# A change to a kernel

A Trainium2 kernel in raw Bass. Each change is traced through the code before it is run; then its result is given, and at the end why.

## The inputs

From the reference program:

~~~python
D_MODEL = 1024
BATCH = 1
SEQ = 1024
DEPTH = 1
N_MEM = 256
HEAD_DIM = 64
MIX_WIDTH = D_MODEL
NSA_HEADS = (MIX_WIDTH // 2) // HEAD_DIM
NSA_KV_GROUPS = 2
NSA_HPG = NSA_HEADS // NSA_KV_GROUPS
NSA_WIDTH = NSA_HEADS * HEAD_DIM
NSA_KV_WIDTH = NSA_KV_GROUPS * HEAD_DIM
CMP_BLOCK = 32
CMP_STRIDE = 16
CMP_HIDDEN = 2 * HEAD_DIM
SEL_BLOCK = 64
SEL_TOPK = 8
WINDOW = 512
Q_BLOCK = 128
RET_HEADS = (MIX_WIDTH - NSA_WIDTH) // HEAD_DIM
RET_WIDTH = RET_HEADS * HEAD_DIM
RET_CHUNK = 128
ROPE_BASE = 10000.0
PROJ_WIDTH = NSA_WIDTH + 6 * NSA_KV_WIDTH + 3 * NSA_HEADS + 4 * RET_WIDTH
PROJ_SPLIT_POINTS = (NSA_WIDTH, NSA_WIDTH + 6 * NSA_KV_WIDTH,
                     NSA_WIDTH + 6 * NSA_KV_WIDTH + 3 * NSA_HEADS)
MEM_HEADS = 4
MEM_WIDTH = MEM_HEADS * HEAD_DIM
N_GROUPS = 4
EXPERTS_PER_GROUP = 8
N_EXPERTS = N_GROUPS * EXPERTS_PER_GROUP
TOP_K_IN_GROUP = 2
EXPERT_FF = D_MODEL // 4
MOE_BLOCK = 128
EPS = 1e-6
NEG_INF = -1e30
FORCE_SCORE = 1e9
~~~

The reference program's inputs, by name, type and shape:

~~~text
x: float32 [1, 1024, 1024]
mem: float32 [1, 256, 1024]
mix_norm: float32 [1, 1024]
w_in: float32 [1, 1024, 3352]
nsa_q_norm: float32 [1, 64]
nsa_kcmp_norm: float32 [1, 64]
nsa_ksel_norm: float32 [1, 64]
nsa_kwin_norm: float32 [1, 64]
cmp_pos_k: float32 [1, 32, 64]
cmp_pos_v: float32 [1, 32, 64]
cmp_k_w1: float32 [1, 2048, 128]
cmp_k_w2: float32 [1, 128, 64]
cmp_v_w1: float32 [1, 2048, 128]
cmp_v_w2: float32 [1, 128, 64]
nsa_out_norm: float32 [1, 512]
ret_out_norm: float32 [1, 512]
w_out: float32 [1, 1024, 1024]
mem_x_norm: float32 [1, 1024]
mem_kv_norm: float32 [1, 1024]
mem_wq: float32 [1, 1024, 256]
mem_wkv: float32 [1, 1024, 512]
mem_q_norm: float32 [1, 64]
mem_k_norm: float32 [1, 64]
mem_wo: float32 [1, 256, 1024]
ffn_norm: float32 [1, 1024]
router_group_w: float32 [1, 1024, 4]
router_group_b: float32 [1, 4]
router_expert_w: float32 [1, 4, 1024, 8]
router_expert_b: float32 [1, 4, 8]
exp_w_gate: float32 [1, 32, 1024, 256]
exp_w_up: float32 [1, 32, 1024, 256]
exp_w_down: float32 [1, 32, 256, 1024]
~~~

## The kernel

This version passes the check below. Parts that the changes do not touch are left out, as marked.

~~~python
from contextlib import ExitStack
import numpy as np
import concourse.bass as bass
from concourse import mybir
F32 = mybir.dt.float32
F32R = mybir.dt.float32r
BF16 = mybir.dt.bfloat16
I32 = mybir.dt.int32
ALU = mybir.AluOpType
ACT = mybir.ActivationFunctionType
AX = mybir.AxisListType
P = 128
D = 1024
S = 1024
KT = D // P
NT = S // P
HD = 64
NH = 8
NG = 2
# ... lines 20 to 28 left out
NE = 32
EG = 8
# ... lines 31 to 36 left out
STEPS = 3
# ... lines 38 to 42 left out
TAKEN = -3e38
# ... lines 44 to 74 left out
def bc(ap, shape):
    return ap.to_broadcast(shape)
# ... lines 77 to 81 left out
def phase_project(nc, m, io):
    with ExitStack() as st:
        sem = phase_semaphores(nc, m)
        sb = lambda n, s, d=F32: st.enter_context(nc.sbuf_tensor(n, s, d))
        ps = lambda n: st.enter_context(nc.psum_tensor(n, [P, 512], F32))
# ... lines 87 to 99 left out
        kt = kd[:].rearrange("p b g a d -> p b g (a d)")
# ... lines 101 to 108 left out
        tp = [ps("tp0"), ps("tp1")]
# ... lines 110 to 129 left out
        with nc.Block() as block:
            @block.sync
            def _(sp):
# ... lines 133 to 155 left out
                for i in range(NT):
                    if i:
                        sp.wait_ge(s["evac"], 5 * i - 2)
# ... lines 159 to 165 left out
                    else:
# ... lines 167 to 175 left out
                        sp.wait_ge(s["evac"], 5 * NT - 2)
# ... lines 177 to 181 left out
            def _(act):
# ... lines 183 to 193 left out
                def evac(i, c):
                    act.wait_ge(s["proj"], 7 * i + c + 1)
                    n = CHUNKS[c][1]
                    src = inn[0] if c == RG else pj[c % 2]
                    nc.scalar.activation(raw[:, c, 0:n], src[:, 0:n], ACT.Copy, scale=xr[:]).then_inc(s["raw"], 1)
                def keep_q(i):
                    act.wait_ge(s["turned"], 5 * i + 3)
# ... lines 201 to 204 left out
                    nc.scalar.activation(qT[:], tp[0][:], ACT.Copy, scale=m.qgain[:]).then_inc(s["evac"], 1)
                    act.wait_ge(s["turned"], 5 * i + 4)
# ... lines 207 to 212 left out
                    nc.scalar.activation(kt[:, 0], tp[1][:, 256:512].rearrange("p (a q) -> p a q", a=2), ACT.Copy,
                                         scale=m.gcol[:, 1:2]).then_inc(s["evac"], 1)
                def keep_k(i):
                    act.wait_ge(s["turned"], 5 * i + 5)
                    nc.scalar.activation(kt[:, 1], tp[0][:, 0:256].rearrange("p (a q) -> p a q", a=2), ACT.Copy,
                                         scale=m.gcol[:, 2:3]).then_inc(s["evac"], 1)
                def body(i, last):
# ... lines 220 to 231 left out
                    act.wait_ge(s["turned"], 5 * i + 1)
                    nc.scalar.activation(rqT[:], tp[1][:].rearrange("p (k q) -> p k q", k=4),
                                         ACT.Copy).then_inc(s["evac"], 1)
                    evac(i, Q)
                    act.wait_ge(s["turned"], 5 * i + 2)
                    nc.scalar.activation(rkT[:], tp[0][:].rearrange("p (k q) -> p k q", k=4),
                                         ACT.Copy).then_inc(s["evac"], 1)
# ... lines 239 to 254 left out
            def _(pool):
# ... lines 256 to 264 left out
                def split(i):
                    pool.wait_ge(s["evac"], 5 * i + 5)
                    for b, t in enumerate((m.ksT, m.kwT)):
                        nc.gpsimd.tensor_copy(t[:, :, bass.ts(i, P)], kt[:, b]).then_inc(s["split"], 1)
                        pool.wait_ge(s["split"], 4 * i + 2 * b + 1)
                        nc.gpsimd.tensor_tensor(t[HD:P, :, bass.ts(i, P)], kt[HD:P, b], t[HD:P, :, bass.ts(i, P)],
                                                ALU.subtract).then_inc(s["split"], 1)
                        pool.wait_ge(s["split"], 4 * i + 2 * b + 2)
# ... lines 273 to 298 left out
            def _(dve):
                def rotate(done, src, dst, cos, sin, last_sem):
# ... lines 301 to 313 left out
                def body(i, last):
# ... lines 315 to 341 left out
                    if i:
                        dve.wait_ge(s["split"], 4 * i)
# ... lines 344 to 384 left out
            def _(pe):
                def turn(bank, pieces):
                    for k, p in enumerate(pieces):
                        last = nc.tensor.transpose(tp[bank][:, k * P:(k + 1) * P], p, m.c("ident"))
                    last.then_inc(s["turned"], 1)
# ... lines 390 to 403 left out
                def turn_q(i):
                    pe.wait_ge(s["qn"], 5 * i + 1)
                    pe.wait_ge(s["evac"], 5 * i + 2)
# ... lines 407 to 419 left out
                def turn_k(i):
                    pe.wait_ge(s["evac"], 5 * i + 3)
                    turn(0, [kd[:, 1, g].rearrange("p a d -> p (a d)") for g in range(NG)])
                def body(i):
# ... lines 424 to 435 left out
                    if i:
                        pe.wait_ge(s["evac"], 5 * i - 1)
# ... lines 438 to 440 left out
                    if i:
                        pe.wait_ge(s["evac"], 5 * i)
                    turn(0, [rk[:, k * P:(k + 1) * P] for k in range(4)])
                    project(i, KV1)
                    pe.wait_ge(s["evac"], 5 * i + 2)
# ... lines 446 to 473 left out
                pe.wait_ge(s["evac"], 5 * NT - 1)
# ... lines 475 to 507 left out
def phase_attend(nc, m, io):
    T = 2
    units = list(attention_units())
    before = list(m.taken)
    m.taken.clear()
    with ExitStack() as st:
        sem = phase_semaphores(nc, m)
        sb = lambda n, s, d=F32: st.enter_context(nc.sbuf_tensor(n, s, d))
# ... lines 516 to 548 left out
        mx, cden = [[sb(f"s{n}{b}", [P, NH]) for b in range(2)] for n in ("mx", "den")]
        imp, notsel = sb("simp", [P, NG, NSEL]), sb("snot", [P, NG, NSEL])
        top = sb("stop", [P, NG, 8])
        sc = m.bank
        tp = [st.enter_context(nc.psum_tensor(f"atp{b}", [P, 512], F32)) for b in range(2)]
# ... lines 554 to 607 left out
        with nc.Block() as block:
            @block.sync
            def _(sp):
# ... lines 611 to 623 left out
                sp.dma_start(m.middle[:], io["middle"]).then_inc(c["late_in"], 16)
# ... lines 625 to 656 left out
            def _(pe):
                def scores(u):
# ... lines 659 to 663 left out
                    if u == PER * m.first_sel:
                        pe.wait_ge(c["cast"], 3)
                        pe.wait_ge(c["nevac"], len(chosen))
                        pe.wait_ge(c["kept"], NT)
                    if u >= 2:
                        pe.wait_ge(s["expd"], u - 1)
# ... lines 670 to 688 left out
                def turn(u):
                    pe.wait_ge(s["expd"], u + 1)
                    for j, (k, n) in enumerate(pieces[u]):
                        f = first_piece[u] + j
                        if f >= 2:
                            pe.wait_ge((s["evac0"], s["evac1"])[f % 2], f // 2)
                        for b in range(n):
                            last = nc.tensor.transpose(tp[f % 2][:, b * P:(b + 1) * P],
                                                       probs[u % 2][:, (k + b) * P:(k + b + 1) * P], m.c("ident"))
                        last.then_inc(s["turned"], 1)
# ... lines 699 to 749 left out
                def turn_compressed():
# ... lines 751 to 755 left out
                    last.then_inc(c["turned"], 1)
                def turn_memory_keys():
                    pe.wait_ge(c["kready"], 1)
                    pe.wait_ge(c["kept"], 1)
# ... lines 760 to 783 left out
                def turn_compressed_probs(k):
# ... lines 785 to 787 left out
                    else:
                        pe.wait_ge(c["kept"], k)
# ... lines 790 to 852 left out
            def evacuate(eng, copy, u, parity, sem_):
                h, at = units[u][2], u // NH
                for j, (k, n) in enumerate(pieces[u]):
                    f = first_piece[u] + j
                    if f % 2 == parity:
                        eng.wait_ge(s["turned"], f + 1)
# ... lines 859 to 862 left out
                        copy(place(at, k, n)[:, :, h, :],
                             tp[f % 2][:, 0:n * P].rearrange("p (k q) -> p k q", k=n)).then_inc(sem_, 1)
            @block.scalar
            def _(act):
                def softmax(u):
                    p, i, h, branch, _, n = units[u]
                    act.wait_ge(s["nmax"], u + 1)
                    if u >= 2:
                        act.wait_ge(s["turned"], first_piece[u - 1])
                    if u % PER == 0 and p >= 2:
                        act.wait_ge(s["weighed"], p - 1)
                    nc.scalar.activation(probs_view(u), score_view(u), ACT.Exp,
                                         bias=nmax[:, u % 4:u % 4 + 1],
                                         accum_out=den[p % 2][:, branch * NH + h:branch * NH + h + 1]
                                                 ).then_inc(s["expd"], 1)
# ... lines 878 to 899 left out
                def compressed_keys():
                    act.wait_ge(c["turned"], 1)
# ... lines 902 to 919 left out
                for u in range(SLOTS_USED):
# ... lines 921 to 945 left out
                    if k is not None:
                        act.wait_ge(c["below"], k + 1)
                        nc.scalar.activation(csc[k % 2], csc[k % 2], ACT.Exp).then_inc(c["expd"], 1)
# ... lines 949 to 959 left out
                    if k is not None:
                        act.wait_ge(c["outed"], k + 1)
                        nc.scalar.activation(gcmp[CHOICE[k]], K1, ACT.Copy).then_inc(c["kept"], 1)
            @block.gpsimd
            def _(pool):
                def split(p):
                    pool.wait_ge(s["q_in"], 64 * p)
                    pool.wait_ge(s["qsplit"], 2 * p)
                    if p >= 2:
                        pool.wait_ge(s["scored"], PER * (p - 1))
                    q = qT[:].rearrange("p a b q -> p (a b) q")
                    nc.gpsimd.tensor_copy(qhi[p % 2][:], q).then_inc(s["qsplit"], 1)
                    pool.wait_ge(s["qsplit"], 2 * p + 1)
                    nc.gpsimd.tensor_tensor(qlo[p % 2][:], q, qhi[p % 2][:], ALU.subtract).then_inc(s["qsplit"], 1)
                def root(out_, in_, n, ready, done):
                    pool.wait_ge(*ready)
                    nc.gpsimd.tensor_tensor(out_, in_, n, ALU.pow).then_inc(done, 1)
                pool.wait_ge(s["qsplit"], 2)
                for u in range(SLOTS_USED):
# ... lines 979 to 987 left out
                    if u == 5:
                        pool.wait_ge(c["late_in"], 16)
# ... lines 990 to 1009 left out
                    if k is not None:
                        i = CHOICE[k]
                        pool.wait_ge(c["kept"], k + 1)
# ... lines 1013 to 1019 left out
            def _(dve):
                done = Chain(dve, s["chain"])
                def maximum(u):
                    n = units[u][5]
                    dve.wait_ge(s["scored"], u + 1)
                    nc.vector.tensor_reduce(nmax[:, u % 4:u % 4 + 1], score_view(u),
                                            AX.XY if n == 5 else AX.X, ALU.max, negate=True).then_inc(s["nmax"], 1)
                def weigh(j):
# ... lines 1028 to 1030 left out
                    if branch == 0:
                        dve.wait_ge(s["expd"], PER * (p + 1))
# ... lines 1033 to 1123 left out
                def total(k):
                    dve.wait_ge(c["expd"], k + 1)
# ... lines 1126 to 1132 left out
                def choose(n):
# ... lines 1134 to 1146 left out
                    nc.vector.tensor_scalar(notsel[:], notsel[:], TAKEN, None, ALU.not_equal).then_inc(c["notsel"], 1)
# ... lines 1148 to 1187 left out
                        total(k)
                    n = chosen_at(u, 9)
                    if n is not None:
                        choose(n)
AGE = dict(A=0, B=2, C=3, D=4, E=5, F=6)
ORDER = "EFDCBA"
TURNS = dict(A=2, B=2, C=1, D=2, E=1, F=2)
def phase_mix(nc, m, io, out):
    steps = [[(X, st - AGE[X]) for X in ORDER if 0 <= st - AGE[X] < NT] for st in range(NT + AGE["F"])]
    use, f = {}, 0
    for step in steps:
# ... lines 1199 to 1204 stand in the diff
        sem = phase_semaphores(nc, m)
        sb = lambda n, s, d=F32: st.enter_context(nc.sbuf_tensor(n, s, d))
        others = sb("x1", [P, NT - 1, ROW])
        row = lambda t: others[:, t - 1, :] if t else m.row0
        x1 = lambda t: row(t)[:, 0:D]
        root = lambda t: row(t)[:, D:D + 1]
        ps = lambda n, w=512: st.enter_context(nc.psum_tensor(n, [P, w], F32))
        o = [m.first[:, 0, :], sb("xo1", [P, D])[:]]
        t1, t2, out7 = [m.tail[:, k * 512:(k + 1) * 512] for k in range(3)]
        gx = sb("xgx", [P, D])
        wr = sb("xwr", [P, KT, 36])
        br = sb("xbr", [P, 36])
# ... lines 1217 to 1223 stand in the diff
        ssA, msA, rsA, ssE, msE = [sb("x" + n, [P, 1]) for n in "ssA msA rsA ssE msE".split()]
        sc = ps("xsc", 1024)
        tp = [ps("xtp0"), ps("xtp1")]
        pj = [ps("xpj0"), ps("xpj1")]
# ... lines 1228 to 1234 stand in the diff
        xv = io["x"].rearrange("(t p) d -> t p d", p=P)
        rv = m.x_d.rearrange("(t p) d -> t p d", p=P)
        nc.clear_and_free_semaphores(before)
        def loaded(t):
            return (o_in[t % 2], 32 * ((t + 1) // 2)) if t else (m.first_in, 32)
        with nc.Block() as block:
            @block.sync
            def _(sp):
                def load(t):
                    if t >= 2:
                        sp.wait_ge(s["turned"], use["A", t - 2] + 2)
# ... lines 1246 to 1253 left out
                sp.dma_start(m.late[:], io["late"]).then_inc(s["late_in"], 16)
                sp.dma_start(m.gainT[:], io["g_ffnT"]).then_inc(s["late_in"], 16)
                sp.wait_ge(s["o7"], 1)
                sp.dma_start(ocv[NT - 1, :, 0:512], out7).then_inc(s["o7out"], 16)
                for step in range(1, len(steps)):
                    if step == NT - 1:
                        sp.wait_ge(s["o7out"], 16)
                    if 1 < step < NT:
                        load(step)
                    if step in (2, 3):
                        load_expert(sp, m, io, (step - 2) * EG, step - 2)
                    t = step - AGE["E"]
                    if 0 <= t < NT:
                        sp.wait_ge(s["x2"], 2 * t + 2)
                        sp.wait_ge(s["rsE"], t + 1)
                        sp.wait_ge(s["cleared"], 2)
                        sp.dma_start(rv[t], row(t)).then_inc(s["kept"], 16)
                        sp.dma_start(av[t], x1(t)).then_inc(s["kept"], 16)
                    if step == NT - 1 + AGE["E"]:
                        sp.wait_ge(s["mmA"], 2 * NT)
                        load_expert(sp, m, io, 2 * EG, 2)
                        sp.wait_ge(s["mmE"], 2 * NT)
                        load_expert(sp, m, io, 3 * EG, 3)
                sp.wait_ge(s["kept"], 32 * NT)
# ... lines 1278 to 1284 stand in the diff
                               D=lambda k: pr[:].rearrange("p h c -> p (h c)")[:, k * P:(k + 1) * P],
                               E=lambda k: om[:, k * P:(k + 1) * P], F=lambda k: x1(t)[:, k * P:(k + 1) * P])[X]
                    if X == "A":
# ... lines 1288 to 1295 stand in the diff
                            last = nc.tensor.transpose(tp[(f + j) % 2][:, k * P:(k + 1) * P], src(4 * j + k),
# ... lines 1297 to 1306 stand in the diff
                    if X not in "ABF":
                        pe.wait_ge(s["evac"], use[X, t] + TURNS[X])
                    if X in "AE":
                        first, second = (t, max(0, t - AGE["E"] + 1)) if X == "A" else (min(NT, t + AGE["E"]), t)
                        w, kt = (m.w_out, KT) if X == "A" else (m.wo, 2)
                        if X == "E":
                            pe.wait_ge(m.wo_in, 16)
                        for half in range(2):
                            if first:
                                pe.wait_ge(s["x1"], 2 * first - 1 + half)
                            if second:
                                pe.wait_ge(s["x2"], 2 * second - 1 + half)
                            dense(X, t, pj[half][:], lambda k: w[:, k, 512 * half:512 * half + 512], 512, kt)
                    elif X == "B":
                        f_before = max(0, t + AGE["B"] - AGE["F"] + 1)
                        pe.wait_ge(m.wq_in, 16)
                        if t:
                            pe.wait_ge(s["qraw"], t)
                        if f_before:
                            pe.wait_ge(s["lg"], min(NT, f_before))
                        dense(X, t, qb[:, 0:256], lambda k: m.wq[:, k, :], 256, KT)
                    elif X == "F":
                        pe.wait_ge(s["w_in"], 48)
                        b_before = min(NT, t + AGE["F"] - AGE["B"])
                        pe.wait_ge(s["qraw"], b_before)
                        if t:
                            pe.wait_ge(s["lg"], t)
                        dense(X, t, qb[:, 0:36], lambda k: wr[:, k, :], 36, KT)
                    elif X == "C":
                        if t:
                            pe.wait_ge(s["expd"], MH * t)
                        for a in range(2):
                            last = nc.tensor.matmul(sc[:, a * 512:(a + 1) * 512], turned_to[X][:, a, :],
                                                    m.kmT[:, a].rearrange("p a c -> p (a c)"), start=True, stop=True)
                        last.then_inc(s["mmC"], 1)
                    elif X == "D":
                        if t:
                            pe.wait_ge(s["om"], t)
                        for h in range(MH):
                            for k in range(2):
                                last = nc.tensor.matmul(ov[:, h * HD:(h + 1) * HD], turned_to[X][:, 2 * h + k, :],
# ... lines 1348 to 1364 stand in the diff
                        act.wait_ge(sm, n * t)
                    for j in range(TURNS[X]):
                        act.wait_ge(s["turned"], f + j + 1)
                        if X == "F":
                            act.wait_ge(s["late_in"], 32)
                            for c in range(4 * j, 4 * j + 4):
                                last = nc.scalar.activation(turned_to[X][:, c, :], tp[(f + j) % 2][:, c % 4 * P:c % 4 * P + P],
                                                            ACT.Copy, scale=m.gainT[:, c:c + 1])
                            last.then_inc(s["evac"], 1)
                            continue
                        k = 4 if TURNS[X] == 2 else 2
                        nc.scalar.activation(turned_to[X][:, 4 * j:4 * j + k, :],
                                             tp[(f + j) % 2][:, 0:k * P].rearrange("p (k q) -> p k q", k=k), ACT.Copy,
                                             scale=m.mqgain[:] if X == "C" else 1.0).then_inc(s["evac"], 1)
                def work(X, t):
                    if X == "A":
                        act.wait_ge(s["x1"], 2 * t + 2)
                        nc.scalar.activation(junk[:], x1(t), ACT.Square, accum_out=ssA[:]).then_inc(s["sqA"], 1)
                    elif X == "E":
                        act.wait_ge(s["x2"], 2 * t + 2)
                        nc.scalar.activation(junk[:], x1(t), ACT.Square, accum_out=ssE[:]).then_inc(s["sqE"], 1)
                    elif X == "B":
                        act.wait_ge(s["mmB"], t + 1)
                        nc.scalar.activation(qraw[:], qb[:, 0:256], ACT.Copy).then_inc(s["qraw"], 1)
                    elif X == "C":
                        act.wait_ge(s["nmax"], t + 1)
                        for h in range(MH):
                            nc.scalar.activation(pr[:, h, :], sc[:, h * NMEM:(h + 1) * NMEM], ACT.Exp,
                                                 bias=nm[:, h:h + 1], accum_out=den[:, h:h + 1]).then_inc(s["expd"], 1)
                def squares_A(st):
                    if 0 <= st - 1 < NT:
                        work("A", st - 1)
                for st, step in enumerate(steps):
                    todo = dict(step)
                    if st < AGE["B"]:
# ... lines 1400 to 1402 left out
                    for X in "EFDC":
                        if X == "D" and "E" in todo:
                            squares_A(st)
                        if X in todo:
                            evac(X, todo[X])
                    if "E" in todo:
                        work("E", todo["E"])
                    for X in "BA":
                        if X in todo:
                            evac(X, todo[X])
                    if "E" not in todo:
                        squares_A(st)
                    for X in "CB":
                        if X in todo:
                            work(X, todo[X])
            @block.gpsimd
            def _(pool):
                nc.gpsimd.memset(others[:, :, D + 1:ROW], 0.0).then_inc(s["cleared"], 1)
                nc.gpsimd.memset(m.row0[:, D + 1:ROW], 0.0).then_inc(s["cleared"], 1)
                pool.wait_ge(s["ms7"], 1)
                nc.gpsimd.tensor_tensor(m.lastpw[:], m.laststat[:], m.mhalf[:, 0:8], ALU.pow).then_inc(s["rs7"], 1)
                for st, step in enumerate(steps):
                    for X, t in sorted(step + [("A", st - 1)] * (0 <= st - 1 < NT), key=lambda job: "EABFDC".index(job[0])):
                        if X in "BE" or X == "A" and t == st - 1:
                            ms, rs, a, b, n = dict(A=(s["msA"], s["rsA"], msA, rsA, 1), B=(s["msB"], s["rsB"], stq, pwq, 4),
                                                   E=(s["msE"], s["rsE"], msE, root(t), 1))[X]
                            pool.wait_ge(ms, t + 1)
                            nc.gpsimd.tensor_tensor(b if X == "E" else b[:], a[:], m.mhalf[:, 0:n], ALU.pow).then_inc(rs, 1)
            @block.vector
            def _(dve):
                done = Chain(dve, s["chain"])
                def residual(t, mm, mark):
                    for half in range(2):
                        c = slice(512 * half, 512 * half + 512)
# ... lines 1437 to 1459 stand in the diff
                        residual(t, s["mmA"], s["x1"])
                    elif X == "H":
                        dve.wait_ge(s["sqA"], t + 1)
                        nc.vector.tensor_scalar(msA[:], ssA[:], 1.0 / D, EPS, ALU.mult, ALU.add).then_inc(s["msA"], 1)
                        dve.wait_ge(s["w_in"], 48)
                        dve.wait_ge(s["rsA"], t + 1)
                        if t >= 2:
                            dve.wait_ge(s["turned"], use["B", t - 2] + 2)
                        nc.vector.scalar_tensor_tensor(h1[t % 2], x1(t), rsA[:], gx[:], ALU.mult,
                                                       ALU.mult).then_inc(s["h1"], 1)
                    elif X == "B":
                        dve.wait_ge(s["qraw"], t + 1)
                        done(nc.vector.tensor_tensor(q2[:], qraw[:], qraw[:], ALU.mult))
                        done(nc.vector.tensor_reduce(stq[:], heads(q2[:], MH), AX.X, ALU.add))
                        nc.vector.tensor_scalar(stq[:], stq[:], 1.0 / HD, EPS, ALU.mult, ALU.add).then_inc(s["msB"], 1)
                        dve.wait_ge(s["rsB"], t + 1)
                        if t:
                            dve.wait_ge(s["turned"], use["C", t - 1] + 1)
                        nc.vector.tensor_tensor(heads(qn[:], MH), heads(qraw[:], MH),
                                                bc(pwq[:].unsqueeze(2), [P, MH, HD]), ALU.mult).then_inc(s["qn"], 1)
                    elif X == "C":
                        dve.wait_ge(s["mmC"], t + 1)
                        if t:
                            dve.wait_ge(s["expd"], MH * t)
                        nc.vector.tensor_reduce(nm[:], heads(sc[:], MH), AX.X, ALU.max, negate=True
                                ).then_inc(s["nmax"], 1)
                    elif X == "D":
                        dve.wait_ge(s["mmD"], t + 1)
                        if t:
                            dve.wait_ge(s["turned"], use["E", t - 1] + 1)
                        nc.vector.tensor_tensor(heads(om[:], MH), heads(ov[:, 0:256], MH),
                                                bc(rden[:].unsqueeze(2), [P, MH, HD]), ALU.mult).then_inc(s["om"], 1)
                    elif X == "E":
                        residual(t, s["mmE"], s["x2"])
                    elif X == "G":
                        dve.wait_ge(s["sqE"], t + 1)
                        nc.vector.tensor_scalar(msE[:], ssE[:], 1.0 / D, EPS, ALU.mult, ALU.add).then_inc(s["msE"], 1)
                    elif X == "F":
                        dve.wait_ge(s["mmF"], t + 1)
                        dve.wait_ge(s["rsE"], t + 1)
                        nc.vector.scalar_tensor_tensor(m.lg[:, t, :], qb[:, 0:36], root(t), br[:], ALU.mult,
                                                       ALU.add).then_inc(s["lg"], 1)
                done(nc.vector.tensor_tensor(t2, t1, t1, ALU.mult))
                done(nc.vector.tensor_reduce(m.laststat[:], heads(t2), AX.X, ALU.add))
                nc.vector.tensor_scalar(m.laststat[:], m.laststat[:], 1.0 / HD, EPS, ALU.mult, ALU.add).then_inc(s["ms7"], 1)
# ... lines 1505 to 1511 stand in the diff
                            done(nc.vector.reciprocal(rden[:], den[:]))
                    todo = dict(step)
                    for X in "EFGHDCB":
                        if X == "H":
                            if 0 <= st - 1 < NT:
                                work("H", st - 1)
                        elif X == "G":
                            if "E" in todo:
                                work("G", todo["E"])
                        elif X in todo:
                            work(X, todo[X])
                    if "F" in todo:
# ... lines 1524 to 1529 stand in the diff
def phase_experts(nc, m, io, out):
    with ExitStack() as st:
        sem = phase_semaphores(nc, m)
        sb = lambda n, s, d=F32: st.enter_context(nc.sbuf_tensor(n, s, d))
        ps = lambda n, w=512: st.enter_context(nc.psum_tensor(n, [P, w], F32))
        idx, to, put = [[sb(f"e{n}{j}", [P, 1], I32) for j in range(k)] for n, k in (("idx", ROWS_RING), ("to", STEPS), ("put", STEPS))]
        mark, omark, ymark, bmark, zero, idle = [
            sb(n, [P, 1], I32) for n in "emark eomark eymark ebmark ezero eidle".split()]
        xg, y = m.xg, m.y
        gs, d = m.gexp, m.dexp
        free = m.early[:, P:]
        hot = m.spare[:, NE * NE:NE * NE + 2 * NT * NE].rearrange("p (k t e) -> p k t e", k=2, t=NT)
        prod = m.spare[:, NE * NE + 2 * NT * NE:].rearrange("p (k t e) -> p k t e", k=2, t=NT)
        diag, less, named = [m.spare[0:NE, k * NE:(k + 1) * NE] for k in range(3)]
        both, rplace = [m.spare[:, 128 + k * 256:128 + (k + 1) * 256].rearrange("p (t e) -> p t e", t=NT) for k in range(2)]
        cmp_ = m.spare[:, 640:640 + 7 * NE].rearrange("p (e j) -> p e j", e=NE)
        cnt, key, rank, item_of, cap, here, more, over, ovst, ones, lane = [
            m.spare[:, NE * NE + 2 * NT * NE + k * NE:NE * NE + 2 * NT * NE + (k + 1) * NE] for k in range(11)]
        low, col, blank = sb("rlow", [P, 4]), sb("rcol", [P, 1]), sb("rblank", [P, 1])
        eboth = free[:, 400:400 + NT * EG].rearrange("p (t e) -> p t e", e=EG)
# ... lines 1550 to 1573 left out
        tp = [ps("etp0"), ps("etp1")]
# ... lines 1575 to 1578 left out
        rs = {n: sem("r_" + n) for n in "gs d shares both counted placed lead led early rhot hit blank ihot mapped keyed ranked laned picked named rowed chain".split()}
# ... lines 1580 to 1583 left out
        kept, back = [[sem(f"e_{n}{j}") for j in range(STEPS)] for n in ("kept", "back")]
# ... lines 1585 to 1591 left out
        def turn(b, j, size):
            n = j if b is None else FIXED + j
            return n // size + 1 if b is None else b + n // size + 1
# ... lines 1595 to 1632 left out
        with nc.Block() as block:
# ... lines 1634 to 1671 left out
            def _(pool):
                def row_of(b, j):
                    return m.rows[:, bass.ds(nth(b, j), 1)]
                def gather(b, j, freed=None):
                    n, k = nth(b, j), place(b, j, ROWS_RING)
                    if freed is not None:
                        pool.wait_ge(s["turned"], 2 * freed + 2)
# ... lines 1679 to 1689 left out
                def bring(b, j, other=None):
                    n, k = nth(b, j), buf(b, j)
                    if b is not None or j >= STEPS:
                        pool.wait_ge(kept[k], 16 * (used(b, j) - 1) if b is None else 16 * (b + used(0, j) - 1))
                    if other is not None:
                        pool.wait_ge(kept[(k + 1) % STEPS], other)
# ... lines 1696 to 1710 left out
                def add(b, j):
# ... lines 1712 to 1717 left out
                    nc.gpsimd.indirect_dma_start(rows_out, bass.IndirectOffsetOnAxis(put[k][:], 0), y[k][:], None,
                                                 bounds_check=S - 1, oob_is_err=False).then_inc(kept[k], 16)
# ... lines 1720 to 1761 left out
                for j in range(STEPS):
                    at = place(0, j, ROWS_RING)
                    pool.wait_ge(got[at], 16 * (last + turn(0, j, ROWS_RING) + (1 if j == 0 else 0)))
                    pool.wait_ge(kept[j], 16 * (last + used(0, j)))
# ... lines 1766 to 1769 left out
            def _(pe):
                def turn_x(b, j):
                    k = place(b, j, ROWS_RING)
                    pe.wait_ge(got[k], 16 * turn(b, j, ROWS_RING))
                    for half in range(2):
# ... lines 1775 to 1778 left out
                        last.then_inc(s["turned"], 1)
# ... lines 1780 to 1840 left out
                nc.tensor.matmul(pp[:, 0:256], m.c("before"), rows, start=True, stop=False)
# ... lines 1842 to 1864 left out
            def _(act):
                def take_x(b, j):
                    act.wait_ge(s["turned"], 2 * nth(b, j) + 1)
                    for c in range(4):
                        nc.scalar.activation(xT[:, c, :], tp[0][:, c * P:(c + 1) * P], ACT.Copy,
                                             scale=m.gainT[:, c:c + 1]).then_inc(s["xT0"], 1)
                def keep_row(b, j):
                    k = buf(b, j)
                    act.wait_ge(got[place(b, j, ROWS_RING)], 16 * turn(b, j, ROWS_RING))
                    if b is not None:
                        act.wait_ge(kept[k], 16 * (b + used(0, j) - 1))
                    elif j >= STEPS:
                        act.wait_ge(kept[k], 16 * (used(b, j) - 1))
# ... lines 1878 to 1897 left out
            def _(dve):
                def take_x(b, j):
                    dve.wait_ge(s["turned"], 2 * nth(b, j) + 2)
                    tt(xT[:, 4:8, :], tp[1][:].rearrange("p (k q) -> p k q", k=4),
                       bc(m.gainT[:, 4:8].unsqueeze(2), [P, 4, P]), ALU.mult).then_inc(s["xT1"], 1)
                tt, ts, red = nc.vector.tensor_tensor, nc.vector.tensor_scalar, nc.vector.tensor_reduce
                def body(b, j):
                    n = nth(b, j)
                    dve.wait_ge(s["silu"], n + 1)
                    dve.wait_ge(got[place(b, j, ROWS_RING)], 16 * turn(b, j, ROWS_RING))
# ... lines 1908 to 2014 left out
                ts(less, key[0:NE, :], col[0:NE, :], None, ALU.is_lt).then_inc(rs["keyed"], 1)
# ... lines 2016 to 2023 left out
                tt(rhot[:, 0:NT], bc(m.c("iota").unsqueeze(1), [P, NT, P]),
                   bc(row[:, 0, :].unsqueeze(2), [P, NT, P]), ALU.is_equal).then_inc(rs["lead"], 1)
# ... lines 2026 to 2063 left out
                ts(m.experts[:, 0:NE], tot[:, 256 + NE:256 + 2 * NE], -1.0, None, ALU.add).then_inc(rs["named"], 1)
                tt(gs[:], m.lg[:, :, 0:4], bc(m.gmax[:].unsqueeze(2), [P, NT, 4]), ALU.subtract).then_inc(rs["gs"], 1)
                tt(d[:], m.top[:, 1], m.top[:, 0], ALU.subtract).then_inc(rs["d"], 1)
# ... lines 2067 to 2093 left out
                tt(hits[:], bc(m.c("item").unsqueeze(1), [P, 2 * NT, MAXI]),
                   bc(flat(item[:]).unsqueeze(2), [P, 2 * NT, MAXI]), ALU.is_equal).then_inc(rs["hit"], 1)
# ... lines 2096 to 2099 left out
                for b in range(2 * NT // PART):
                    c = slice(b * PART, (b + 1) * PART)
                    tt(rhot[:, c], bc(m.c("iota").unsqueeze(1), [P, PART, P]),
                       bc(flat(row)[:, c].unsqueeze(2), [P, PART, P]), ALU.is_equal).then_inc(rs["rhot"], 1)
# ... lines 2104 to 2111 left out
def build(nc, io, out):
    with ExitStack() as st:
        sb = lambda n, s, d=F32: st.enter_context(nc.sbuf_tensor(n, s, d))
        sem = lambda n: st.enter_context(nc.semaphore(n))
# ... lines 2116 to 2125 left out
        m.gainT = sb("gainT", [P, KT])
# ... lines 2127 to 2156 left out
        with ExitStack() as st2:
# ... lines 2158 to 2162 left out
            m.bank = [st2.enter_context(nc.psum_tensor(f"asc{b}", [P, S], F32)) for b in range(2)]
# ... lines 2164 to 2175 left out
        m.lg = sb("lg", [P, NT, 36])
        m.gmax, m.ghot, m.top = sb("gmax", [P, NT]), sb("ghot", [P, NT, 4]), sb("top", [P, 2, NT])
        m.ehot = sb("ehot", [P, 2, NT, EG])
# ... lines 2179 to 2193 left out
def early_tables():
# ... lines 2195 to 2199 left out
    lg = np.log1p(-2.0 ** (-5.0 - np.arange(NH)))
# ... lines 2201 to 2252 left out
def rope_tables():
# ... lines 2254 to 2256 left out
    lg = np.log1p(-2.0 ** (-5.0 - np.arange(NH)))
    place = (np.arange(S) % P + 1.0)[:, None, None]
    up, down = np.exp(place * lg[None, :, None]), np.exp(-place * lg[None, :, None]) * HD ** -0.5
    parts = [f(ang)[:, None, :] * w for w in (up, down) for f in (np.cos, np.sin)]
# ... lines 2261 to 2304 left out
~~~

## The check

Each version is built for the chip and then run in the instruction-level simulator with its race detector on. The run must end, and the outputs must be finite and agree with the reference within bounds. A version can fail by a data race, a semaphore race, a deadlock, NaN or inf, wrong values, a read of memory that it has not written, or a refusal by the build. The simulator fills memory that was never written with NaN and refuses most reads of bytes that still belong to an earlier tile.

## Change 1, to the kernel above

~~~diff
--- before.py
+++ after.py
@@ -1199,6 +1199,8 @@
         for X, t in step:
             use[X, t] = f
             f += TURNS[X]
+    LAST = ("F", NT - 1)
+    assert steps[-2:] == [[("E", NT - 1), ("F", NT - 2)], [LAST]]
     before = list(m.taken)
     m.taken.clear()
     with ExitStack() as st:
@@ -1217,7 +1219,7 @@
         junk = sb("xjunk", [P, D], BF16)
         h1 = [sb("xh1", [P, D])[:], m.tail[:, 0:D]]
         pr = sb("xpr", [P, MH, NMEM])
-        big, e8, key, km = [sb("x" + n, [P, c]) for n, c in (("big", NE), ("e8", EG), ("key", EG), ("km", 1))]
+        big, e8, key, km = [sb("x" + n, [P, c]) for n, c in (("big", 2 * NE), ("e8", 2 * EG), ("key", 2 * EG), ("km", 2))]
         qraw, qn, q2, om = [sb("x" + n, [P, 256]) for n in "qraw qn q2 om".split()]
         turned_to = {X: sb("xT" + X, [P, n, P]) for X, n in dict(A=8, B=8, C=2, D=8, E=2, F=8).items()}
         nm, den, rden, stq, pwq = [sb("x" + n, [P, 4]) for n in "nm den rden stq pwq".split()]
@@ -1228,7 +1230,7 @@
         qb, ov = ps("xqb"), ps("xov")
         s = {n: sem("x_" + n) for n in (
             "w_in turned evac mmA mmB mmC mmD mmE mmF x1 x2 sqA sqE msA msE msB rsA rsE rsB h1 cleared qraw qn nmax "
-            "expd om lg chain late_in kept ms7 rs7 o7 o7out").split()}
+            "expd om lg chain late_in kept evac7 ms7 rs7 o7 o7out").split()}
         av = out.rearrange("b (t p) d -> (b t) p d", p=P)
         o_in = [sem("x_o0"), sem("x_o1")]
         ocv = m.oc_d.rearrange("(t p) d -> t p d", p=P)
@@ -1278,7 +1280,7 @@
                 sp.wait_ge(s["late_in"], 32)
             @block.tensor
             def _(pe):
-                def turn(X, t):
+                def turn(X, t, parts=None):
                     f = use[X, t]
                     src = dict(A=lambda k: o[t % 2][:, k * P:(k + 1) * P], B=lambda k: h1[t % 2][:, k * P:(k + 1) * P],
                                C=lambda k: qn[:, k * P:(k + 1) * P],
@@ -1288,8 +1290,8 @@
                         pe.wait_ge(*loaded(t))
                     else:
                         ready, n = dict(B=(s["h1"], 1), C=(s["qn"], 1), D=(s["expd"], MH), E=(s["om"], 1), F=(s["x2"], 2))[X]
-                        pe.wait_ge(ready, n * (t + 1))
-                    for j in range(TURNS[X]):
+                        pe.wait_ge(ready, n * (t + 1) if parts is None else n * t + parts[0] + 1)
+                    for j in range(TURNS[X]) if parts is None else parts:
                         if f + j >= 2:
                             pe.wait_ge(s["evac"], f + j - 1)
                         for k in range(4 if TURNS[X] == 2 else 2):
@@ -1297,10 +1299,14 @@
                                                        m.c("ident"))
                         last.then_inc(s["turned"], 1)
                 def dense(X, t, out, w, n, kt):
+                    src = turned_to["A" if (X, t) == LAST else X]
                     for k in range(kt):
                         if kt == KT and k in (0, 4):
-                            pe.wait_ge(s["evac"], use[X, t] + 1 + k // 4)
-                        last = nc.tensor.matmul(out, turned_to[X][:, k, :], w(k), start=k == 0, stop=k == kt - 1)
+                            if (X, t) == LAST:
+                                pe.wait_ge(s["evac7"], 1 + k // 4)
+                            else:
+                                pe.wait_ge(s["evac"], use[X, t] + 1 + k // 4)
+                        last = nc.tensor.matmul(out, src[:, k, :], w(k), start=k == 0, stop=k == kt - 1)
                     last.then_inc(finished[X], 1)
                 finished = dict(A=s["mmA"], B=s["mmB"], C=s["mmC"], D=s["mmD"], E=s["mmE"], F=s["mmF"])
                 def product(X, t):
@@ -1348,17 +1354,26 @@
                                                         m.vm[:, k, h * HD:(h + 1) * HD], start=k == 0, stop=k == 1)
                         last.then_inc(s["mmD"], 1)
                 pe.wait_ge(m.w_out_in, 16)
-                for step in steps:
+                for step in steps[:-2]:
                     for k, (X, t) in enumerate(step):
                         turn(X, t)
                         if k:
                             product(*step[k - 1])
                     product(*step[-1])
+                turn("E", NT - 1)
+                turn("F", NT - 2)
+                product("E", NT - 1)
+                turn(*LAST, parts=[0])
+                product("F", NT - 2)
+                turn(*LAST, parts=[1])
+                product(*LAST)
                 keep_warm(nc, m, sc[:, 0:512], 3)
             @block.scalar
             def _(act):
                 counts = dict(A=(s["mmA"], 2), B=(s["mmB"], 1), C=(s["mmC"], 1), D=(s["mmD"], 1), E=(s["mmE"], 2), F=(s["mmF"], 1))
                 def evac(X, t):
+                    if (X, t) == LAST:
+                        return
                     f = use[X, t]
                     if t:
                         sm, n = counts[X]
@@ -1437,23 +1452,50 @@
                         dve.wait_ge(mm, 2 * t + half + 1)
                         nc.vector.tensor_tensor(x1(t)[:, c], x1(t)[:, c], pj[half][:], ALU.add).then_inc(mark, 1)
                         dve.wait_ge(mark, 2 * t + half + 1)
+                def turned_last(j):
+                    dve.wait_ge(s["turned"], use[LAST] + j + 1)
+                    c = slice(4 * j, 4 * j + 4)
+                    nc.vector.tensor_tensor(turned_to["A"][:, c, :], tp[(use[LAST] + j) % 2][:].rearrange("p (k q) -> p k q", k=4),
+                                            bc(m.gainT[:, c].unsqueeze(2), [P, 4, P]), ALU.mult).then_inc(s["evac7"], 1)
+                def hottest_two(src, mx, n, k, out):
+                    wide = [P, 2, n]
+                    done(nc.vector.tensor_reduce(mx, src, AX.X, ALU.max))
+                    done(nc.vector.tensor_tensor(k, src, bc(mx.unsqueeze(2), wide), ALU.is_equal))
+                    done(nc.vector.tensor_tensor(k, k, bc(m.c("pref8")[:, 0:n].unsqueeze(1), wide), ALU.mult))
+                    done(nc.vector.tensor_reduce(km[:], k, AX.X, ALU.max))
+                    done(nc.vector.tensor_tensor(out, k, bc(km[:].unsqueeze(2), wide), ALU.is_equal))
+                def choose_last_two():
+                    dve.wait_ge(s["lg"], NT)
+                    two = slice(NT - 2, NT)
+                    key2, e2 = [t[:].rearrange("p (t e) -> p t e", t=2) for t in (key, e8)]
+                    big2 = big[:].rearrange("p (t g e) -> p t e g", t=2, g=4)
+                    hottest_two(m.lg[:, two, 0:4], m.gmax[:, two], 4, key2[:, :, 0:4], m.ghot[:, two, :])
+                    for k in range(2):
+                        t = NT - 2 + k
+                        last = nc.vector.tensor_tensor(big2[:, k], m.lg[:, t, 4:36].rearrange("p (g e) -> p e g", g=4),
+                                                       bc(m.ghot[:, t, :].unsqueeze(1), [P, EG, 4]), ALU.mult)
+                    done(last)
+                    done(nc.vector.tensor_reduce(e2, big2, AX.X, ALU.add))
+                    hottest_two(e2, m.top[:, 0, two], EG, key2, m.ehot[:, 0, two, :])
+                    done(nc.vector.scalar_tensor_tensor(e2, m.ehot[:, 0, two, :], TAKEN, e2, ALU.mult, ALU.add))
+                    hottest_two(e2, m.top[:, 1, two], EG, key2, m.ehot[:, 1, two, :])
                 def hottest(src, mx, n, k, out):
                     done(nc.vector.tensor_reduce(mx, src, AX.X, ALU.max))
                     done(nc.vector.scalar_tensor_tensor(k, src, mx, m.c("pref8")[:, 0:n], ALU.is_equal, ALU.mult))
-                    done(nc.vector.tensor_reduce(km[:], k, AX.X, ALU.max))
-                    done(nc.vector.tensor_scalar(out, k, km[:], None, ALU.is_equal))
+                    done(nc.vector.tensor_reduce(km[:, 0:1], k, AX.X, ALU.max))
+                    done(nc.vector.tensor_scalar(out, k, km[:, 0:1], None, ALU.is_equal))
                 def choose(t):
                     dve.wait_ge(s["lg"], t + 1)
                     if t == 0:
                         dve.wait_ge(s["late_in"], 32)
                     G, E = m.lg[:, t, 0:4], m.lg[:, t, 4:36].rearrange("p (g e) -> p e g", g=4)
                     hottest(G, m.gmax[:, t:t + 1], 4, key[:, 0:4], m.ghot[:, t, :])
-                    done(nc.vector.tensor_tensor(big[:].rearrange("p (g e) -> p e g", g=4), E,
+                    done(nc.vector.tensor_tensor(big[:, 0:NE].rearrange("p (g e) -> p e g", g=4), E,
                                                  bc(m.ghot[:, t, :].unsqueeze(1), [P, EG, 4]), ALU.mult))
-                    done(nc.vector.tensor_reduce(e8[:], big[:].rearrange("p (g e) -> p e g", g=4), AX.X, ALU.add))
-                    hottest(e8[:], m.top[:, 0, t:t + 1], EG, key[:], m.ehot[:, 0, t, :])
-                    done(nc.vector.scalar_tensor_tensor(e8[:], m.ehot[:, 0, t, :], TAKEN, e8[:], ALU.mult, ALU.add))
-                    hottest(e8[:], m.top[:, 1, t:t + 1], EG, key[:], m.ehot[:, 1, t, :])
+                    done(nc.vector.tensor_reduce(e8[:, 0:EG], big[:, 0:NE].rearrange("p (g e) -> p e g", g=4), AX.X, ALU.add))
+                    hottest(e8[:, 0:EG], m.top[:, 0, t:t + 1], EG, key[:, 0:EG], m.ehot[:, 0, t, :])
+                    done(nc.vector.scalar_tensor_tensor(e8[:, 0:EG], m.ehot[:, 0, t, :], TAKEN, e8[:, 0:EG], ALU.mult, ALU.add))
+                    hottest(e8[:, 0:EG], m.top[:, 1, t:t + 1], EG, key[:, 0:EG], m.ehot[:, 1, t, :])
                 def work(X, t):
                     if X == "A":
                         dve.wait_ge(*loaded(t))
@@ -1505,7 +1547,7 @@
                 dve.wait_ge(s["rs7"], 1)
                 done(nc.vector.tensor_tensor(heads(t1), heads(t1), bc(m.lastpw[:].unsqueeze(2), [P, NH, HD]), ALU.mult))
                 nc.vector.tensor_tensor(out7, t1, m.gout, ALU.mult).then_inc(s["o7"], 1)
-                for st, step in enumerate(steps):
+                for st, step in enumerate(steps[:-2]):
                     for X, t in step:
                         if X == "D":
                             dve.wait_ge(s["expd"], MH * (t + 1))
@@ -1524,6 +1566,13 @@
                         choose(todo["F"])
                     if "A" in todo:
                         work("A", todo["A"])
+                work("E", NT - 1)
+                turned_last(0)
+                work("G", NT - 1)
+                work("F", NT - 2)
+                turned_last(1)
+                work(*LAST)
+                choose_last_two()
 def spread(t):
     n = MAXI - BASE
     return t[:, BASE:BASE + STEPS * n].rearrange("p (o j) -> p o j", j=STEPS)[:, :, 1]
~~~

### Trace

1. Inventory, in diff order.
 - phase_mix head: adds `LAST = ("F", NT - 1)` and an assert on `steps[-2:]`.
 - Buffers: `big` grows to 64 columns, `e8` and `key` to 16, `km` to 2. Growth is about 200 bytes per partition.
 - Semaphore `evac7` is added.
 - PE `turn`: gains `parts`, altering the ready wait and the range of j.
 - PE `dense`: LAST reads `turned_to["A"]` and waits on `evac7`.
 - PE loop: runs `steps[:-2]`, then a hand-written tail that splits the F7 turn around product F6.
 - ACT `evac`: returns at once for LAST.
 - DVE: adds `turned_last`, `hottest_two`, `choose_last_two`; `hottest` and `choose` take slices of the wider buffers.
 - DVE loop: runs `steps[:-2]`, then E7, turned_last(0), G7, F6, turned_last(1), F7, choose_last_two.

2. Does the assert hold? NT=8, so there are 14 steps. At st=12, E gives t=7 and F gives t=6, while D would give 8, out of range. At st=13 only F with t=7 remains. The order string "EFDCBA" puts E before F. The assert holds. Each t takes 2+2+1+2+1+2=10 turns, 80 in all. So use[E,7]=75, use[F,6]=76, use[F,7]=78.

3. PE tail, turns. `turn("E", 7)` needs om 8, set by D7 in DVE step 11. `turn("F", 6)` waits x2 14 and evac 75, then 76; E7's evacuation makes evac 76. `turn(*LAST, parts=[0])` waits x2 `2*7+0+1`=15, and j=0 reads columns 0:512, which is residual half 0. It waits evac 77, which is the drain of f=76 from tp[0]. Part 1 waits x2 16 and evac 78, the drain of f=77 from tp[1]. The counts match the bytes. DVE may write half 1 of x1(7) during part 0, but those columns are disjoint.

4. Could the missing evac increments stop anything? evac now ends at 78. The last waiters printed are part 1 (78) and product F6 (77, 78). LAST's dense uses evac7 at 1 and 2. Nothing printed asks for 79 or 80. The lines inside `keep_warm` are left out.

5. Reuse of `turned_to["A"]`. The old content was written by ACT for A7 and read by mmA. DVE passed `dve.wait_ge(mm, 2 * t + half + 1)` with mmA 16 in residual A7, long before `turned_last(0)`. The overwrite is ordered. ACT never writes it again. gainT's load is covered by DVE's wait on late_in 32 in `choose(0)`.

6. Progress through the tail. DVE E7 waits mmE 15 and 16; product E7 precedes part 0 on PE. turned_last(0) waits turned 79, given by part 0, whose needs are x2 15 and evac 77. ACT step 12 runs evac E7, then evac F6 (turned 77, 78), then work E7 (x2 16, already given). G7 waits sqE 8, from that work. F6 waits mmF 7, whose product needs evac 78 and lg 6. turned_last(1) waits turned 80. F7's product needs lg 7 and evac7 2. No cycle appears.

7. PSUM banks. DVE reads tp[0] for f=78 while ACT may read tp[1] for f=77, which are different banks. PE writes tp[1] in part 1 only after evac 78. F7's matmul into qb waits lg 7, after F6's DVE read. No collision follows.

8. The DVE order has changed: G7 now comes before F6. Which waits did F6 provide for G7? G writes `msE[:]`, a single [P,1] buffer: `nc.vector.tensor_scalar(msE[:], ssE[:], ...).then_inc(s["msE"], 1)`. Pool reads it: `pool.wait_ge(ms, t + 1)`, then `tensor_tensor(..., a[:], ..., ALU.pow).then_inc(rs, 1)` with a=msE and rs=rsE. So G(t) overwrites what Pool reads for t-1, and needs rsE ≥ t.
 - Middle trip, st=11: order "EFGHDCB". F5 waits `dve.wait_ge(s["rsE"], t + 1)` = 6, then G6 writes msE. Pool's read for t=5 is finished.
 - Old st=12: F6 waits rsE 7, then G7 writes msE. This was ordered.
 - New tail: `work("G", NT - 1)` precedes `work("F", NT - 2)`. DVE's last observed rsE is 6, from F5. Pool's read of msE for t=6 is what raises rsE to 7.

9. Is there an indirect edge to Pool's t=6 read? DVE's waits between G6 and the write in G7 are as follows.
 - D7: mmD 8 and turned use[E,6]+1. These come from PE, which has waited on expd, evac and om by then.
 - choose(5): lg 6, produced by DVE itself, and the chain.
 - E7: mmE 15 and 16, and x2. PE's waits there are x1, x2, evac and wo_in.
 - turned 79: x2 15 and evac 77. ACT's evac waits are turned, mmF and late_in.
 - sqE 8: ACT waits x2 16.

 None of PE's or ACT's printed waits names rsE. Its only other waiter is SP, with `sp.wait_ge(s["rsE"], t + 1)`, whose DMAs raise kept, which DVE does not wait on. Its later load_expert calls feed no wait in this DVE path. Pool's earlier products rsA, rsB and rs7 precede E6 in Pool's queue (B7 is at step 9). Nothing orders Pool's read of msE (t=6) with DVE's write (t=7). The Trainium skill's overview page says engines run in parallel and synchronize only through semaphores, so elapsed time does not supply the order.

10. Does msE's count rescue it? Pool's msE ≥ 7 is satisfied by G6, and G7 merely makes it 8. That protects read-after-write but not this write-after-read. The missing edge stays missing.

11. ssE: ACT overwrites it for E7 only after x2 16, which DVE raises after G6 in its queue. `root(t)` has a distinct column for each t, and F6 still waits rsE 7 before reading it.

12. choose_last_two: key2 and e2 are [P,2,8], big2 is [P,2,8,4], gmax[:, two] is [P,2], and the broadcasts agree. m.lg rows 6 and 7 are awaited with lg 8. All operands are SBUF and fp32, and turned_last has one PSUM input. Pref8 times the equality mask matches the old fused form, so the values agree. The first `big2` write carries no increment, but the next write on the same strict FIFO queue does and is awaited.

13. Weighing. The counts, banks, progress and values come out consistent. The one fault is the unordered pair on msE: Pool's pow for t=6 against DVE's G7. The absence of the edge does not depend on the schedule, so the race detector should report it even if the values come out right. The forecast is a data race in the mix phase's tail.

Verdict before the run: it fails with a data race (chance of passing: 4 in 100).

### Result

The version failed with a data race.

~~~text
RaceCondition: Single-core race (core 0)
WRITE(xmsE) without proper synchronization with prior op READ(xmsE) which is Pool instruction #161, but this WRITE is only synchronized with Pool instructions through #160.
Prior Instruction I-7812 :  PL TensorTensor wait:S[x_msE]>=7 out=[dt.float32@x1_set+6184:[[7224, 128], [1, 1]]] in=[dt.float32@xmsE_set:[[1, 128], [1, 1]], dt.float32@mhalf_set:[[16, 128], [1, 1]]] op=AluOpType.pow  update:S[x_rsE]++1
Current Instruction I-8339 : DVE TensorScalarPtr wait:S[x_sqE]>=8 out=[dt.float32@xmsE_set:[[1, 128], [1, 1]]] in=[dt.float32@xssE_set:[[1, 128], [1, 1]], 0.0009765625, 0.000001] op0=AluOpType.mult reverse0=False op1=AluOpType.add reverse1=False apply_transpose=False is_tensor_scalar_addr=False is_scalar_tensor_tensor=False is_tensor_tensor_scan=False negate_second_output=False  update:S[x_msE]++1
~~~

## Trying a fix

Steps 8 and 9 found this: Pool #161 is the t=6 pow reading `xmsE`, and DVE I-8339, waiting x_sqE>=8, is G7's write, synchronized only through #160. G must itself wait for rsE ≥ t, which keeps G7 ahead of F6 and guards every trip.

~~~diff
--- before.py
+++ after.py
@@ -1535,4 +1535,6 @@
                         residual(t, s["mmE"], s["x2"])
                     elif X == "G":
+                        if t:
+                            dve.wait_ge(s["rsE"], t)
                         dve.wait_ge(s["sqE"], t + 1)
                         nc.vector.tensor_scalar(msE[:], ssE[:], 1.0 / D, EPS, ALU.mult, ALU.add).then_inc(s["msE"], 1)
~~~

Pool raises rsE to t after its read of msE for t-1, so G(t) is now ordered behind that read. In the tail rsE 7 needs only msE 7, which G6 gives, so no cycle arises; on earlier trips F(t-1) has already waited for the same count. No buffer or semaphore is added. The remaining risk is a second race in the new tail that this one hid. Chance of passing: 88 in 100.

The patched version passed the check.

The pass confirms that a wait for rsE ≥ t before G's write closes the race and that the race hid no second fault the check can see; the patched version was not run on a chip. The patch cures the fault. It gives up only the overlap of G7 with Pool's t=6 pow. For t from 1 to 6 the wait adds no order, since F had already waited for that count.

## Why change 1 failed

The rule is that bytes another engine reads may be overwritten only by a write that semaphore waits, direct or through other engines, or an all-engine barrier between the two, order after that read. It follows from the Trainium skill's big-picture page: engines run in parallel, are ordered only by semaphores, and unsynchronized access to the same memory is a real hazard.

Before the change, order "EFGHDCB" put F6's `dve.wait_ge(s["rsE"], t + 1)` in front of G7. After the change, a chip with a late Pool could take t=7's mean square for row 6's root. This was not run on a chip.

The trace in hindsight. Step 8 decided it, with step 9 closing the indirect paths. One statement is false, in step 9: "ACT's evac waits are turned, mmF and late_in". The evac of E7 also waits mmE 14 through `act.wait_ge(sm, n * t)`; PE raises it, so no path to Pool appears. These numbers recount: 80 turns, use[F,7]=78, evac ending at 78, about 200 bytes of growth. Step 12 partly rested on left-out lines for the `pref8` table. The patched version's pass settles the doubts about evac counts, `turned_to["A"]`, progress and `choose_last_two` as far as the simulator checks them.

To carry over. When a change reorders jobs that ran in a fixed order, list the semaphore waits each job gave its successor, and check every reused buffer that another engine reads for a lost write-after-read order.
